# First feed-forward stage: up-projections of the middle groups moved to wide two-bank matmuls, with PSUM banks regrouped into pairs

A Trainium2 kernel in raw Bass, reviewed for correctness before it was run.

## The reference

~~~python
import math
import jax, jax.numpy as jnp
from jax import lax
import numpy as np
D_MODEL = 1024
BATCH = 1
SEQ = 256
DEPTH = 2
CHUNK = 64
N_MIXERS = 2
D_FF = 2816
PLE_DIM = 256
S5_GROUP = 16
S5_GROUPS = D_MODEL // S5_GROUP
S5_STATE = 64
SB_HEAD_DIM = 64
SB_HEADS = D_MODEL // SB_HEAD_DIM
Q_BLOCK = 128
N_A = (DEPTH + 1) // 2
N_B = DEPTH // 2
EPS = 1e-6
DT_MIN = 1e-3
DT_MAX = 1e-1
kernel_name = 'hybrid_s5_stickbreaking_macaron'
def rmsnorm(x, g):
    xf = x.astype(jnp.float32)
    y = xf * lax.rsqrt(jnp.mean(xf * xf, axis=-1, keepdims=True) + EPS)
    return (y * g.astype(jnp.float32)).astype(x.dtype)
def swiglu(x, w1, w3, w2):
    return (jax.nn.silu(x @ w1) * (x @ w3)) @ w2
def _cmul(ar, ai, br, bi):
    return ar * br - ai * bi, ar * bi + ai * br
def _s5_combine(e1, e2):
    a1r, a1i, b1r, b1i = e1
    a2r, a2i, b2r, b2i = e2
    ar, ai = _cmul(a2r, a2i, a1r, a1i)
    cr, ci = _cmul(a2r, a2i, b1r, b1i)
    return ar, ai, cr + b2r, ci + b2i
def s5_mixer(h, w_in, a_re, a_im, log_dt, b_re, b_im, c_re, c_im, d_skip, w_glu):
    bsz, seq_len, _ = h.shape
    f32 = jnp.float32
    u = h @ w_in
    ug = u.astype(f32).reshape(bsz, seq_len, S5_GROUPS, S5_GROUP)
    lam_re = jnp.minimum(a_re.astype(f32), -1e-4)
    lam_im = a_im.astype(f32)
    dt = jnp.exp(log_dt.astype(f32))[:, None]
    mag = jnp.exp(lam_re * dt)
    abar_re = mag * jnp.cos(lam_im * dt)
    abar_im = mag * jnp.sin(lam_im * dt)
    den = lam_re * lam_re + lam_im * lam_im
    nr = abar_re - 1.0
    ni = abar_im
    fr = (nr * lam_re + ni * lam_im) / den
    fi = (ni * lam_re - nr * lam_im) / den
    bre = b_re.astype(f32)
    bim = b_im.astype(f32)
    bbar_re = fr[..., None] * bre - fi[..., None] * bim
    bbar_im = fr[..., None] * bim + fi[..., None] * bre
    bu_re = jnp.einsum('blgh,gph->blgp', ug, bbar_re)
    bu_im = jnp.einsum('blgh,gph->blgp', ug, bbar_im)
    a_seq_re = jnp.broadcast_to(abar_re, (1, seq_len, S5_GROUPS, S5_STATE))
    a_seq_im = jnp.broadcast_to(abar_im, (1, seq_len, S5_GROUPS, S5_STATE))
    _, _, s_re, s_im = lax.associative_scan(
        _s5_combine, (a_seq_re, a_seq_im, bu_re, bu_im), axis=1)
    y = (jnp.einsum('blgp,ghp->blgh', s_re, c_re.astype(f32))
         - jnp.einsum('blgp,ghp->blgh', s_im, c_im.astype(f32)))
    y = y.reshape(bsz, seq_len, D_MODEL) + d_skip.astype(f32) * u.astype(f32)
    z = jax.nn.gelu(y).astype(h.dtype)
    z_out, z_gate = jnp.split(z @ w_glu, 2, axis=-1)
    return z_out * jax.nn.sigmoid(z_gate)
def stick_breaking_mixer(h, w_qkv, w_o):
    bsz, seq_len, _ = h.shape
    qkv = (h @ w_qkv).reshape(bsz, seq_len, 3, SB_HEADS, SB_HEAD_DIM)
    q = qkv[:, :, 0].transpose(0, 2, 1, 3)
    k = qkv[:, :, 1].transpose(0, 2, 1, 3)
    v = qkv[:, :, 2].transpose(0, 2, 1, 3)
    scale = SB_HEAD_DIM ** -0.5
    outs = []
    for blk in range(seq_len // Q_BLOCK):
        start = blk * Q_BLOCK
        end = start + Q_BLOCK
        qb = q[:, :, start:end]
        kb = k[:, :, :end]
        vb = v[:, :, :end]
        z = jnp.einsum('bhqd,bhkd->bhqk', qb, kb).astype(jnp.float32) * scale
        t_pos = start + jnp.arange(Q_BLOCK)[:, None]
        s_pos = jnp.arange(end)[None, :]
        strict = s_pos < t_pos
        log_keep = jnp.where(strict, jax.nn.log_sigmoid(-z), 0.0)
        later = lax.cumsum(log_keep, axis=3, reverse=True) - log_keep
        att = jnp.where(strict, jnp.exp(jax.nn.log_sigmoid(z) + later), 0.0)
        outs.append(jnp.einsum('bhqk,bhkd->bhqd', att.astype(vb.dtype), vb))
    o = jnp.concatenate(outs, axis=2).transpose(0, 2, 1, 3).reshape(bsz, seq_len, D_MODEL)
    return o @ w_o
def setup_inputs(seed: int = 0) -> dict:
    key = jax.random.key(seed)
    ks = jax.random.split(key, 32)
    f32 = jnp.float32
    nrm = lambda k, shape, s: jax.random.normal(k, shape, f32) * s
    gain = lambda k, shape: 1.0 + 0.02 * jax.random.normal(k, shape, f32)
    d_in = D_MODEL ** -0.5
    a_im0 = math.pi * jnp.arange(S5_STATE, dtype=f32)
    return {
        'x': jax.random.normal(ks[0], (BATCH, SEQ, D_MODEL), f32),
        'p': jax.random.normal(ks[1], (DEPTH, BATCH, SEQ, PLE_DIM), f32),
        'ffn1_norm': gain(ks[2], (DEPTH, D_MODEL)),
        'ffn1_w1': nrm(ks[3], (DEPTH, D_MODEL, D_FF), d_in),
        'ffn1_w3': nrm(ks[4], (DEPTH, D_MODEL, D_FF), d_in),
        'ffn1_w2': nrm(ks[5], (DEPTH, D_FF, D_MODEL), D_FF ** -0.5),
        'mix_norm': gain(ks[6], (DEPTH, D_MODEL)),
        'ffn2_norm': gain(ks[7], (DEPTH, D_MODEL)),
        'ffn2_w1': nrm(ks[8], (DEPTH, D_MODEL, D_FF), d_in),
        'ffn2_w3': nrm(ks[9], (DEPTH, D_MODEL, D_FF), d_in),
        'ffn2_w2': nrm(ks[10], (DEPTH, D_FF, D_MODEL), D_FF ** -0.5),
        'ple_norm': gain(ks[11], (DEPTH, D_MODEL)),
        'ple_proj': nrm(ks[12], (DEPTH, PLE_DIM, D_MODEL), PLE_DIM ** -0.5),
        'ple_gate': nrm(ks[13], (DEPTH, D_MODEL, D_MODEL), d_in),
        's5_w_in': nrm(ks[14], (N_A, D_MODEL, D_MODEL), d_in),
        's5_a_re': -0.5 + 0.01 * jax.random.normal(ks[15], (N_A, S5_GROUPS, S5_STATE), f32),
        's5_a_im': a_im0 + 0.01 * jax.random.normal(ks[16], (N_A, S5_GROUPS, S5_STATE), f32),
        's5_log_dt': jax.random.uniform(ks[17], (N_A, S5_GROUPS), f32,
                                        math.log(DT_MIN), math.log(DT_MAX)),
        's5_b_re': nrm(ks[18], (N_A, S5_GROUPS, S5_STATE, S5_GROUP), (2 * S5_GROUP) ** -0.5),
        's5_b_im': nrm(ks[19], (N_A, S5_GROUPS, S5_STATE, S5_GROUP), (2 * S5_GROUP) ** -0.5),
        's5_c_re': nrm(ks[20], (N_A, S5_GROUPS, S5_GROUP, S5_STATE), S5_STATE ** -0.5),
        's5_c_im': nrm(ks[21], (N_A, S5_GROUPS, S5_GROUP, S5_STATE), S5_STATE ** -0.5),
        's5_d': jax.random.normal(ks[22], (N_A, D_MODEL), f32),
        's5_w_glu': nrm(ks[23], (N_A, D_MODEL, 2 * D_MODEL), d_in),
        'sb_w_qkv': nrm(ks[24], (N_B, D_MODEL, 3 * D_MODEL), d_in),
        'sb_w_o': nrm(ks[25], (N_B, D_MODEL, D_MODEL), d_in),
        'final_norm': gain(ks[26], (D_MODEL,)),
    }
def reference(x, p, ffn1_norm, ffn1_w1, ffn1_w3, ffn1_w2, mix_norm, ffn2_norm,
              ffn2_w1, ffn2_w3, ffn2_w2, ple_norm, ple_proj, ple_gate,
              s5_w_in, s5_a_re, s5_a_im, s5_log_dt, s5_b_re, s5_b_im,
              s5_c_re, s5_c_im, s5_d, s5_w_glu, sb_w_qkv, sb_w_o, final_norm):
    h = x
    for i in range(DEPTH):
        h = h + 0.5 * swiglu(rmsnorm(h, ffn1_norm[i]), ffn1_w1[i], ffn1_w3[i], ffn1_w2[i])
        hn = rmsnorm(h, mix_norm[i])
        j = i // N_MIXERS
        if i % N_MIXERS == 0:
            m = s5_mixer(hn, s5_w_in[j], s5_a_re[j], s5_a_im[j], s5_log_dt[j],
                         s5_b_re[j], s5_b_im[j], s5_c_re[j], s5_c_im[j],
                         s5_d[j], s5_w_glu[j])
        else:
            m = stick_breaking_mixer(hn, sb_w_qkv[j], sb_w_o[j])
        h = h + m
        h = h + 0.5 * swiglu(rmsnorm(h, ffn2_norm[i]), ffn2_w1[i], ffn2_w3[i], ffn2_w2[i])
        gate = jax.nn.sigmoid(rmsnorm(h, ple_norm[i]) @ ple_gate[i])
        h = h + (p[i].astype(h.dtype) @ ple_proj[i]) * gate
    return rmsnorm(h, final_norm)
_drawn_inputs = setup_inputs
def setup_inputs(seed=0):
    import zlib
    import numpy as np
    out = dict(_drawn_inputs(seed))
    spreads = {}
    factors = {'ffn1_norm': 5.244,
     'mix_norm': 12.838,
     'ffn2_norm': 6.251,
     'ple_norm': 64.0,
     's5_a_re': 64.0,
     's5_b_re': 3.119,
     's5_b_im': 3.188,
     's5_c_re': 3.149,
     's5_c_im': 3.158,
     'final_norm': 7.837}
    for name, (base, spread) in spreads.items():
        noise = np.random.default_rng([zlib.crc32(name.encode()), seed]).standard_normal(out[name].shape)
        drawn = base * np.exp(spread * noise) if base else spread * noise
        out[name] = __import__('jax').numpy.asarray(drawn.astype(out[name].dtype))
    for name, factor in factors.items():
        out[name] = (out[name] * factor).astype(out[name].dtype)
    return out
~~~

## The kernel before

This version passed the check below.

Parts that the change does not touch are left out, as marked.

~~~python
from contextlib import ExitStack
import concourse.bass as bass
from concourse import mybir
F32 = mybir.dt.float32
F32R = mybir.dt.float32r
BF16 = mybir.dt.bfloat16
ALU = mybir.AluOpType
ACT = mybir.ActivationFunctionType
P = 128
EPS = 1e-6
HALF = [0, 0, 1, 0, 1, 0, 1, 0, 1, 0]
TURN = 6.28125, 0.0019354820251464844, -1.7484556e-07
ROUND = 12582912.0
class Stage:
    def __init__(self, kind, layer, index, first_chunk, operand, ffn, gates, ples):
        self.kind, self.layer = kind, layer
        self.v = index
        self.n0 = first_chunk
        self.u = operand
        self.f = ffn
        self.e = gates
        self.q = ples
CHUNKS = {"ffn1": 66, "ffn2": 66, "s5": 24, "attn": 32, "ple": 10, "final": 0}
SETS = {"ffn1": 1, "ffn2": 1, "s5": 2, "attn": 2, "ple": 1, "final": 0}
KINDS = [("ffn1", 0), ("s5", 0), ("ffn2", 0), ("ple", 0), ("ffn1", 1), ("attn", 1), ("ffn2", 1), ("ple", 1), ("final", 1)]
FFN_IN_TWO = 68
# ... lines 27 to 35 left out
def hybrid_trunk(nc, x, p, ffn1_norm, ffn1_w1, ffn1_w3, ffn1_w2, mix_norm, ffn2_norm, ffn2_w1, ffn2_w3, ffn2_w2,
                 ple_norm, ple_proj, ple_gate, s5_w_in, s5_a_re, s5_a_im, s5_log_dt, s5_b_re, s5_b_im,
                 s5_c_re, s5_c_im, s5_d, s5_w_glu, sb_w_qkv, sb_w_o, final_norm, out, kinds=KINDS):
    _, T, D = x.shape
    DFF = ffn1_w1.shape[2]
    KD = D // P
    TB = T // P
    NG = DFF // 256
    NB = KD // 2
    RING = 3
    stages, n_chunks = plan(kinds)
    NH, DH = 16, 64
    SCALE = DH ** -0.5
    MASKED = -1e30
    H, S = s5_b_re.shape[3], s5_b_re.shape[2]
    NQ = D // (2 * H)
    TAU, NC = 4, T // 4
    QG = 8
    STEPS = NH + 2
    DEPTH = 3
# ... lines 56 to 58 left out
    with ExitStack() as ctx:
# ... lines 60 to 70 left out
        def sem(name):
            return ctx.enter_context(nc.semaphore(name))
# ... lines 73 to 125 left out
        g_all = sb("g_all", [P, 2 * NG, 2, T], F32R, at=mixer)
        low_part = sb("low_part", [P, 2, 2, T], at=mixer + 16 * NG * T)
        kT = sb("kT", [P, KD, T], at=mixer)
        qT = sb("qT", [P, KD, T], at=mixer + 4 * KD * T)
        val = sb("val", [P, TB, D], at=mixer + 8 * KD * T)
        HW = T + P
        z_abs, z_exp, z_log, drop, att = (sb(name, [P, DEPTH, HW], at=mixer + 12 * KD * T + 4 * DEPTH * HW * i)
                                           for i, name in enumerate(("z_abs", "z_exp", "z_log", "drop", "att")))
        drop_both = sb("drop_both", [P, DEPTH, 2, HW], F32R, at=mixer + 12 * KD * T + 20 * DEPTH * HW)
        assert top[0] <= nc.sbuf_usable_end
        pairs = [ctx.enter_context(nc.psum_tensor(f"acc{b}", [P, 2, 2, T], F32)) for b in range(NB // 2)]
        acc = [pairs[b // 2][:, b % 2] for b in range(NB)]
        bank = [ctx.enter_context(nc.psum_tensor(f"bank{b}", [P, 2, T], F32)) for b in range(2)]
        stat = ctx.enter_context(nc.psum_tensor("stat", [P, 512], F32))
        misc = ctx.enter_context(nc.psum_tensor("misc", [P, 512], F32))
        raw_landed = [sem(f"raw_landed{s}") for s in range(RING)]
        hi_done, lo_done, pe_done = sem("hi_done"), sem("lo_done"), sem("pe_done")
        rows_landed = sem("rows_landed")
        first_gain_landed, gains_landed = sem("first_gain_landed"), sem("gains_landed")
        consts_ready = sem("consts_ready")
        ident_zeroed = sem("ident_zeroed")
        x_turned = sem("x_turned")
        p_landed = sem("p_landed")
        p_turned = sem("p_turned")
        p_hi_done, p_lo_done = sem("p_hi_done"), sem("p_lo_done")
        gate_taken, gate_ready, gated = sem("gate_taken"), sem("gate_ready"), sem("gated")
        masks_made = sem("masks_made")
# ... lines 153 to 185 left out
        squared = sem("squared")
        squares_used = sem("squares_used")
        sum_ready = sem("sum_ready")
        sum_col = sem("sum_col")
        mean_ready = sem("mean_ready")
        r_ready = sem("r_ready")
        diag_ready = sem("diag_ready")
        r_spread = sem("r_spread")
        r_row_ready = sem("r_row_ready")
        a_taken, b_taken = sem("a_taken"), sem("b_taken")
        low_copied, a_normed, down_summed = sem("low_copied"), sem("a_normed"), sem("down_summed")
        silu_done, prod_done = sem("silu_done"), sem("prod_done")
        g_hi_done, g_lo_done = sem("g_hi_done"), sem("g_lo_done")
        out_turned = sem("out_turned")
        out_rows = [sem("out_rows0"), sem("out_rows1")]
        stored = sem("stored")
        scaled = sem("scaled")
        def gain_col(st, k):
            i = (8 if st.kind == "final" else 2 * norm_of[st.kind] + st.layer) * KD + k
            return gain[:, i:i + 1]
        def a_chunk(w, half, col):
            return w[half * 512:(half + 1) * 512, col].rearrange("(k p) c -> p k c", p=P)
        def slot_a(buf, n):
            return buf[:, n % RING, :].rearrange("p (k c) -> p k c", k=4)
        GATE, OUT = 0, 1
        GLU = [(w, j, half) for half in range(2) for j in range(NB) for w in (GATE, OUT) if (w, j) != (OUT, NB - 1)] + \
              [(OUT, NB - 1, half) for half in range(2)]
        glu_bank = [[bank[0], bank[1], acc[2], stat], [acc[0], acc[1], acc[3], misc]]
        BETWEEN = {(3, 2): [("spread", 0)], (3, 3): [("in", 0, 0), ("in", 0, 1)],
# ... lines 215 to 223 left out
        DVE_WORK = {1: [("mean",)], 2: [("row",), ("place", 0)], 3: [("place", 1), ("back", 0)], 4: [("scan", 0)],
# ... lines 225 to 227 left out
        ACT_WORK = {2: [("place", 0)], 4: [("place", 1)], 6: [("place", 2), ("gelu", 0), ("high", 0)],
                    7: [("gelu", 1), ("place", 3), ("high", 1)], 10: [("gelu", 2), ("high", 2)], 13: [("gelu", 3), ("high", 3)]}
        def x_bank(g):
            return [acc[1].rearrange("p a t -> p (a t)"), acc[2].rearrange("p a t -> p (a t)")] if g == NB - 1 else \
                [acc[3].rearrange("p a t -> p (a t)"), misc[:, :]]
        y_bank = [stat, acc[0].rearrange("p a t -> p (a t)"), stat, misc]
        def c_half(b, i, e):
            t = acc[b].rearrange("p a t -> p (a t)").rearrange("p (q e h) -> p q e h", e=2, h=H)
            return c_in[S * e:S * e + S, i, 16 * b:16 * b + 16, :], t[S * i:S * i + S, :, e, :]
        z_set = [o.u + 1 for o in stages if o.kind == "s5"]
        def peeled(nxt):
            return 3 if nxt.kind == "s5" else 1
        PACE = [57, 59, 60, 61, 62, 63, 64]
        HALVES_AT = [(2, 5), (3, 2), (3, 6), (4, 4), (5, 2), (5, 6), (6, 4), (7, 2)]
        def block_at(c):
            i = c - (CHUNKS["ffn1"] - 4 - NQ // 2 + 1)
            return i if 0 <= i < NQ // 2 else None
        def block_rows(b, c):
            return within[b].rearrange("p (i c) x -> p i c x", c=4)[:, :, c, :]
        def operand(u, k):
            if u in z_set:
                return [z_ops[:, i, k // 2, k % 2, :] for i in range(2)]
            return op_hi[:, HALF[u], k, :], op_lo[:, HALF[u], k, :]
        OUT_ORDER = [(j, half) for half in range(2) for j in range(NB)]
        out_bank = [bank[0], bank[1], stat.rearrange("p (k t) -> p k t", k=2), misc.rearrange("p (k t) -> p k t", k=2)]
# ... lines 253 to 257 left out
        Z_BANKS = len(z_bank)
# ... lines 259 to 261 left out
        def _(sp):
            def load(n, slot, src, shape_k):
                if not isinstance(n, int) or n >= RING:
                    sp.wait_ge(lo_done, n - (RING - 1))
                dst = raw[:, slot, :]
                if shape_k:
                    dst = raw[:, slot, 0:src.shape[1] * src.shape[2]].rearrange("p (k c) -> p k c", k=src.shape[1])
                sp.dma_start(dst, src).then_inc(raw_landed[slot], 16)
            def load_s5_parameters():
                sp.dma_start(s5_rows[:, 0, :], s5_a_re[0].rearrange("(q e) p -> q (e p)", e=2)).then_inc(s5_landed, 16)
# ... lines 272 to 279 left out
            def load_ffn(st):
                w1, w3, w2 = (w[st.layer] for w in ffn_weights[st.kind])
                def pair(w, n, s, g):
                    for half in range(2):
                        load(n + half, (s + half) % RING, a_chunk(w, half, bass.ds(g * 256, 256)), True)
# ... lines 285 to 371 left out
        def _(pool):
# ... lines 373 to 410 left out
            def s5_parameters():
                lam_re, lam_im, dt, skip_col, decay_log, angle, mag, cos, sin, fr, fi, t0, t1, t2 = range(14)
                A, F, E = 14, 22, 0
# ... lines 414 to 488 left out
                def behind_low_parts(o_re, o_im, a_re, a_im, b_re, b_im, x, y):
                    pool.wait_ge(lo_done, PACE[0])
                    tt(x, a_re, b_re)
                    pool.wait_ge(lo_done, PACE[1])
                    tt(y, a_im, b_im)
                    pool.wait_ge(lo_done, PACE[2])
                    tt(o_re, x, y, ALU.subtract)
                    pool.wait_ge(lo_done, PACE[3])
                    tt(x, a_re, b_im)
                    pool.wait_ge(lo_done, PACE[4])
                    tt(y, a_im, b_re)
                    pool.wait_ge(lo_done, PACE[5])
                    tt(o_im, x, y, ALU.add)
                    pool.wait_ge(lo_done, PACE[6])
                n, cur, new = 1, fr, E
                while n < NC:
# ... lines 505 to 531 left out
        def _(act):
# ... lines 533 to 535 left out
            act.dma_start(gain_rows[8 * KD:9 * KD, :], final_norm.rearrange("(k p) -> k p", p=P))\
                .then_inc(gains_landed, 16)
            def split_hi(n, slot, uses, width=1024):
                act.wait_ge(raw_landed[slot], uses * 16)
                if not isinstance(n, int) or n >= RING:
                    act.wait_ge(pe_done, n - (RING - 1))
                act.activation(w_hi[:, slot, 0:width], raw[:, slot, 0:width], ACT.Copy).then_inc(hi_done, 1)
            def split(n, width=1024):
                if n < n_chunks:
# ... lines 545 to 550 left out
            def square(v, b):
                act.wait_ge(x_new, 4 * v + b + 1)
                if b >= 2 or v > 0:
                    act.wait_ge(squares_used, 4 * v + 2 * (b >= 2))
                act.activation(squares[:, b % 2], xT[:, 2 * b:2 * b + 2, :], ACT.Square).then_inc(squared, 1)
            def prep(v, u, banks=range(NB)):
                for b in banks:
                    if u is not None:
                        high_parts(v, u, b)
                    square(v, b)
            def ffn(st, nxt):
                n0, base = st.n0, NG * st.f
                def do_silu(g):
                    act.wait_ge(a_taken, base + g + 1)
                    if st.f or not isinstance(g, int) or g:
                        act.wait_ge(prod_done, base + g)
                    act.activation(silu[:, :, :], a_n[:, :, :], ACT.Silu).then_inc(silu_done, 1)
                def do_g_hi(g, half):
                    act.wait_ge(prod_done, base + g + 1)
                    act.activation(g_hi[:, half], prod[:, :, :], ACT.Copy).then_inc(g_hi_done, 1)
                split(n0 + 3)
                s5_take()
                split(n0 + 4)
                c_take(0)
                split(n0 + 5)
                s5_phasors()
# ... lines 577 to 586 left out
                        if (g, j) == (2, 3):
                            zero_state(0)
                        if (g, j) == (2, 6):
                            zero_state(1)
                        if (g, j) == (4, 2):
                            first_state()
                def group(g):
                    n = g * 6 + (n0 - 2)
                    part(n, 2, g)
                    do_g_hi(g - 1, 0)
                    part(n, 3, g)
                    part(n, 4, g)
                    if nxt.kind == "s5" and isinstance(g, int) and g == 1:
                        c_take(1)
                    part(n, 5, g)
                    do_silu(g)
                    part(n, 6, g)
                    if not isinstance(g, int) or g < NG - 1:
                        part(n, 7, g)
                if nxt.kind == "s5":
                    for g in range(1, NG - peeled(nxt)):
                        group(g)
                else:
                    with act.Fori(1, NG - peeled(nxt)) as g:
                        group(g)
                for g in range(NG - peeled(nxt), NG):
                    group(g)
                n = n0 + 6 * (NG - 1) - 2
                do_g_hi(NG - 1, 1)
                part(n, 7, NG - 1)
# ... lines 617 to 620 left out
            def ffn_in_two(st, nxt):
                n0, base = st.n0, NG * st.f
                def copy_low(h, n):
                    act.wait_ge(pe_done, n)
                    act.activation(low_part[:, h], pairs[h][:, :, 1, :], ACT.Copy).then_inc(low_copied, 1)
                for g in range(NG):
                    n = n0 + 4 * g
# ... lines 628 to 632 left out
                    act.wait_ge(a_normed, NG * (st.f - 1) + g + 1)
                    act.activation(silu[:, :, :], a_n[:, :, :], ACT.Silu).then_inc(silu_done, 1)
                    if g == 0 and nxt.kind == "ple":
                        p_high(nxt.q)
# ... lines 637 to 640 left out
                    split(n + 6)
                    act.wait_ge(prod_done, base + g + 1)
                    act.activation(g_all[:, 2 * g:2 * g + 2, 0, :], prod[:, :, :], ACT.Copy).then_inc(g_hi_done, 1)
                for d in range(24):
                    j = d // 6
# ... lines 646 to 657 left out
            def ple(st, nxt):
# ... lines 659 to 662 left out
                for j in range(groups):
                    act.wait_ge(gate_taken, 4 * st.q + j + 1)
                    if st.e or j:
                        act.wait_ge(gated, st.e + j)
                    act.activation(silu[:, :, :], a_n[:, :, :], ACT.Sigmoid).then_inc(gate_ready, 1)
                    if j < NB - 1:
                        split(st.n0 + 6 + 2 * j)
# ... lines 670 to 675 left out
            def last_tiles(st, nxt):
                j = NB - 1
                for m in range(2):
                    act.wait_ge(gate_taken, 4 * st.q + j + m + 1)
                    act.wait_ge(gated, st.e + j)
                    act.activation(silu[:, m, :], a_n[:, m, :], ACT.Sigmoid).then_inc(gate_ready, 1)
                act.wait_ge(squares_used, 4 * nxt.v + 2)
                for m in range(2):
                    act.wait_ge(x_new, 4 * nxt.v + j + m + 1)
                    act.activation(squares[:, j % 2, m], xT[:, 2 * j + m, :], ACT.Square).then_inc(squared, 1)
            def s5_in():
                act.wait_ge(s5_landed, 16 * 4)
                act.activation(s5_rows[:, 2, :].rearrange("q (e p) -> q e p", e=2),
                               dt_rows[:, :].unsqueeze(2).broadcast_to([NQ, 2, S]), ACT.Copy).then_inc(rows_spread, 1)
            def s5_take():
                act.wait_ge(s5_turned, 1)
                act.activation(small[:, 2, :], misc[:, P + NQ * 2:P + NQ * 3], ACT.Exp).then_inc(small_ready, 1)
                act.activation(small[:, 0:2, :].rearrange("p i q -> p (i q)"), misc[:, P:P + 2 * NQ], ACT.Copy)\
                    .then_inc(small_ready, 1)
                act.activation(small[:, 3, 0:KD], misc[:, P + NQ * 3:P + NQ * 3 + KD], ACT.Copy).then_inc(small_ready, 1)
            def c_take(b):
                act.wait_ge(c_turned, b + 1)
# ... lines 698 to 702 left out
            def zero_state(i):
                half = w_state_out[:, 1, 16 * i:16 * i + 16].rearrange("p q t e h -> p (q t e h)")
                act.activation(half.rearrange("p (n c) -> p n c", c=P), zeros_b[:, :].unsqueeze(1).broadcast_to([P, 20, P]),
                               ACT.Copy).then_inc(state_zeroed, 1)
            def first_state():
                act.wait_ge(state_zeroed, 4)
                act.wait_ge(c_ready, 2)
                for e in range(2):
                    r = slice(64 * e, 64 * e + 64)
                    for part in range(2):
                        act.activation(w_state_out[r, part, :, 0, e, :], c_in[r, part], ACT.Copy).then_inc(state_first, 1)
            def place_halves(i):
                act.wait_ge(dense_ready, 2 * i + 2)
# ... lines 716 to 883 left out
        def _(dve):
            def split_lo(n, slot, width=1024):
                dve.wait_ge(hi_done, n + 1)
                dve.tensor_tensor(w_lo[:, slot, 0:width], raw[:, slot, 0:width], w_hi[:, slot, 0:width].bitcast(F32),
                                  ALU.subtract).then_inc(lo_done, 1)
            def split(n, width=1024):
                if n < n_chunks:
# ... lines 891 to 900 left out
            def square_sums(v, b):
                dve.wait_ge(squared, 4 * v + b + 1)
                if b == 1:
                    if v:
                        dve.wait_ge(sum_col, v)
                    dve.tensor_tensor(square_sum[:, :, :], squares[:, 0], squares[:, 1], ALU.add).then_inc(squares_used, 2)
                    return
                dve.wait_ge(squares_used, 4 * v + b)
# ... lines 909 to 913 left out
            def stat_mean(v):
                dve.wait_ge(sum_col, v + 1)
                dve.tensor_scalar(mean_sq[:, :], stat[:, 0:TB], 1.0 / D, EPS, ALU.mult, ALU.add).then_inc(mean_ready, 1)
            def stat_diag(v):
                dve.wait_ge(r_ready, v + 1)
# ... lines 919 to 921 left out
            def stat_row(v):
                dve.wait_ge(r_spread, v + 1)
                dve.tensor_copy(r_row[:, :], stat[:, 256:256 + T]).then_inc(r_row_ready, 1)
            def residual_from_acc(v, u, f, n):
                dve.wait_ge(x_new, 4 * v)
# ... lines 927 to 945 left out
            def s5_angles():
                dve.wait_ge(small_ready, 3)
                link(dve.tensor_tensor(angle, lam_im, dt, ALU.mult), wait=False)
                link(dve.tensor_scalar(lam_re, lam_re, -1e-4, None, ALU.min))
# ... lines 950 to 966 left out
            def ffn(st, nxt):
                n0, base, v = st.n0, NG * st.f, st.v
                def take_a(n, g):
                    dve.wait_ge(pe_done, n + 1)
                    if st.f or not isinstance(g, int) or g:
                        dve.wait_ge(silu_done, base + g)
                    dve.tensor_tensor(a_n[:, :, :], bank[0][:, :, :], r_bc, ALU.mult).then_inc(a_taken, 1)
                def take_b(n, g):
                    dve.wait_ge(pe_done, n + 1)
                    dve.tensor_tensor(b_n[:, :, :], bank[1][:, :, :], r_bc, ALU.mult).then_inc(b_taken, 1)
                    dve.wait_ge(silu_done, base + g + 1)
                    dve.wait_ge(b_taken, base + g + 1)
                    if st.f or not isinstance(g, int) or g:
                        dve.wait_ge(g_hi_done, base + g)
                    dve.tensor_tensor(prod[:, :, :], silu[:, :, :], b_n[:, :, :], ALU.mult).then_inc(prod_done, 1)
                def do_g_lo(g, half):
                    dve.wait_ge(g_hi_done, base + g + 1)
                    dve.tensor_tensor(g_lo[:, half], prod[:, :, :], g_hi[:, half].bitcast(F32), ALU.subtract)\
                        .then_inc(g_lo_done, 1)
                split(n0 + 3)
                stat_mean(v)
                s5_angles()
                split(n0 + 4)
                stat_diag(v)
                s5_angles_reduced()
                stat_row(v)
                dve.wait_ge(r_row_ready, v + 1)
                take_a(n0 + 1, 0)
                s5_squares()
                s5_inverse()
                split(n0 + 5)
                take_b(n0 + 3, 0)
                def part(n, j):
                    split_lo(n + j, (n0 + j - 2) % RING)
                    if nxt.kind == "s5" and isinstance(n, int):
                        s5_blocks(n + j - 3 - n0)
                def group(g):
                    n = g * 6 + (n0 - 2)
                    part(n, 2)
                    do_g_lo(g - 1, 0)
                    part(n, 3)
                    part(n, 4)
                    take_a(n + 1, g)
                    part(n, 5)
                    if isinstance(g, int) and g == NG - 1:
                        take_b(n + 3, g)
                        part(n, 6)
                    else:
                        part(n, 6)
                        take_b(n + 3, g)
                        part(n, 7)
                with dve.Fori(1, NG - peeled(nxt)) as g:
                    group(g)
                for g in range(NG - peeled(nxt), NG):
                    group(g)
                n = n0 + 6 * (NG - 1) - 2
                do_g_lo(NG - 1, 1)
                part(n, 7)
                split(n + 8)
                residual_from_acc(nxt.v, nxt.u if nxt.kind != "final" else None, st.f, n + 9)
            def ffn_in_two(st, nxt):
                n0, base, v = st.n0, NG * st.f, st.v
                normed, summed = NG * (st.f - 1), NB * (st.f - 1)
                copied = (2 * NG + NB) * (st.f - 1)
                def sum_a(g):
                    dve.wait_ge(pe_done, n0 + 4 * g + 2)
                    dve.wait_ge(low_copied, copied + 2 * g + 1)
                    dve.wait_ge(silu_done, base + g)
                    dve.tensor_tensor(a_n[:, :, :], pairs[0][:, :, 0, :], low_part[:, 0], ALU.add).then_inc(a_taken, 1)
                def norm_a(g):
                    dve.wait_ge(a_taken, base + g + 1)
                    dve.tensor_tensor(a_n[:, :, :], a_n[:, :, :], r_bc, ALU.mult).then_inc(a_normed, 1)
                def take_b(g):
                    dve.wait_ge(pe_done, n0 + 4 * g + 4)
                    dve.wait_ge(low_copied, copied + 2 * g + 2)
                    dve.tensor_tensor(b_n[:, :, :], pairs[1][:, :, 0, :], low_part[:, 1], ALU.add).then_inc(b_taken, 1)
                    dve.wait_ge(silu_done, base + g + 1)
                    dve.wait_ge(b_taken, base + g + 1)
                    dve.wait_ge(g_hi_done, base + g)
                    dve.tensor_tensor(prod[:, :, :], silu[:, :, :], b_n[:, :, :], ALU.mult).then_inc(prod_done, 1)
                def low_g(g):
                    dve.wait_ge(g_hi_done, base + g + 1)
                    dve.tensor_tensor(g_all[:, 2 * g:2 * g + 2, 1, :], prod[:, :, :], g_all[:, 2 * g:2 * g + 2, 0, :].bitcast(F32),
                                      ALU.subtract).then_inc(g_lo_done, 1)
                def residual(j):
                    y, xj = pairs[j % 2], xT[:, 2 * j:2 * j + 2, :]
                    dve.wait_ge(pe_done, n0 + 50 + 6 * j)
                    dve.wait_ge(low_copied, copied + 2 * NG + j + 1)
                    dve.tensor_tensor(b_n[:, :, :], y[:, :, 0, :], low_part[:, j % 2], ALU.add).then_inc(down_summed, 1)
                    dve.wait_ge(down_summed, 2 * (summed + j) + 1)
                    dve.scalar_tensor_tensor(out=b_n[:, :, :], in0=b_n[:, :, :], scalar=0.5, in1=r_bc, op0=ALU.mult, op1=ALU.mult)\
                        .then_inc(down_summed, 1)
                    dve.wait_ge(down_summed, 2 * (summed + j) + 2)
                    dve.wait_ge(x_new, 4 * nxt.v)
                    dve.tensor_tensor(xj, xj, b_n[:, :, :], ALU.add).then_inc(x_new, 1)
                for g in range(NG):
                    n = n0 + 4 * g
# ... lines 1064 to 1071 left out
                    else:
# ... lines 1073 to 1076 left out
                        stat_row(v)
                        dve.wait_ge(r_row_ready, v + 1)
                        norm_a(g)
                    take_b(g)
# ... lines 1081 to 1100 left out
            def ple(st, nxt):
# ... lines 1102 to 1109 left out
                stat_row(st.v)
                dve.wait_ge(r_row_ready, st.v + 1)
                for j in range(NB - 1 if nxt.kind == "final" else NB):
                    dve.wait_ge(pe_done, n0 + 4 + 2 * j)
                    if st.e or j:
                        dve.wait_ge(gate_ready, st.e + j)
                    dve.tensor_tensor(a_n[:, :, :], ple_bank[j][:, :, :], r_bc, ALU.mult).then_inc(gate_taken, 1)
                    if j:
                        op_low(v, u, j - 1)
                    if j == 2:
                        square_sums(v, 1)
                    dve.wait_ge(gate_ready, st.e + j + 1)
                    dve.tensor_tensor(b_n[:, :, :], proj_bank[j][:, :, :], silu[:, :, :], ALU.mult).then_inc(gated, 1)
                    dve.wait_ge(gated, st.e + j + 1)
                    dve.wait_ge(x_new, 4 * v)
                    xj = xT[:, 2 * j:2 * j + 2, :]
                    dve.tensor_tensor(xj, xj, b_n[:, :, :], ALU.add).then_inc(x_new, 1)
                    if nxt.kind == "final" and j < NB - 2:
                        dve.wait_ge(x_new, 4 * v + j + 1)
# ... lines 1129 to 1183 left out
            def s5(st, nxt):
# ... lines 1185 to 1193 left out
                A, B, C, E = (t.rearrange("p a t -> p (a t)") for t in (a_n, b_n, silu, prod))
# ... lines 1195 to 1393 left out
        def _(pe):
# ... lines 1395 to 1653 left out
            def attention(st):
                n0, u = st.n0, st.u
                o_set[0] = u + 1
                for i in range(8):
                    n, half = n0 + i, i // 4
                    pe.wait_ge(lo_done, n + 1)
                    for kk in range(2):
                        k = 2 * (i % 4) + kk
# ... lines 1662 to 1670 left out
                        if kk == 1:
                            mm.then_inc(pe_done, 1)
                        if i == 3 and kk == 0:
                            stat_sum(st.v)
# ... lines 1675 to 1696 left out
                        out_part(3, range(2, 4))
                        out_part(4, range(2))
                    else:
                        out_part(4, range(2, 3))
                        middle(s)
                        out_part(5, range(3))
                    if 0 < s <= NH:
                        exponent(s - 1)
                out_part(4, range(3, 4))
                out_part(5, range(3, 4))
                out_part(6, range(4))
                out_part(7, range(4))
            def wide(h, m, wh, wl, x, first, last):
                pe.matmul(pairs[h][:, m].rearrange("p i t -> p (i t)"), wh, x.rearrange("p i t -> p (i t)"), start=first,
                          stop=False, skip_group_check=True)
                return pe.matmul(pairs[h][:, m, 0, :], wl, x[:, 0, :], start=False, stop=last, skip_group_check=True)
            def ffn_in_two(st, nxt):
                n0, base, v, u = st.n0, NG * st.f, st.v, st.u
                def up(n, h, half, ready=True, hooks={}):
                    slot = n % RING
                    pe.wait_ge(lo_done, n + 1)
                    for kk in range(4):
                        k = 4 * half + kk
                        if not ready:
                            pe.wait_ge(op_lo_done, KD * u + k + 1)
                        for m in range(2):
                            cols = slice((kk * 2 + m) * P, (kk * 2 + m + 1) * P)
                            mm = wide(h, m, w_hi[:, slot, cols], w_lo[:, slot, cols], op_both[:, HALF[u], k], k == 0, k == KD - 1)
                        if kk == 3:
                            mm.then_inc(pe_done, 1)
                        if k in hooks:
                            hooks[k]()
                pe.wait_ge(x_new, 4 * v + 2)
                for g in range(NG):
                    n = n0 + 4 * g
                    if g:
                        pe.wait_ge(a_taken, base + g)
                    for half in range(2):
                        up(n + half, 0, half, ready=g > 0)
                    if g == 0:
# ... lines 1737 to 1744 left out
                    else:
                        pe.wait_ge(b_taken, base + g)
                        for half in range(2):
                            up(n + 2 + half, 1, half)
                for j in range(NB):
                    h = j % 2
                    if j < 2:
                        pe.wait_ge((a_taken, b_taken)[h], base + NG)
                    else:
                        pe.wait_ge(down_summed, 2 * (NB * (st.f - 1) + j - 2) + 1)
                    for c in range(6):
                        n = n0 + 44 + 6 * j + c
                        pe.wait_ge(lo_done, n + 1)
                        kks = range(4 if c < 5 else 2)
                        for kk in kks:
                            f = 4 * c + kk
                            if j == 0 and f % 2 == 0:
                                pe.wait_ge(g_lo_done, base + f // 2 + 1)
                            for m in range(2):
                                cols = slice((kk * 2 + m) * P, (kk * 2 + m + 1) * P)
                                mm = wide(h, m, w_hi[:, n % RING, cols], w_lo[:, n % RING, cols], g_all[:, f], f == 0,
                                          f == 2 * NG - 1)
                        mm.then_inc(pe_done, 1)
            def turn_p(q):
                pe.wait_ge(p_landed, 16 * (q + 1))
                pe.wait_ge(gain_ready, 2)
                for kt in range(2):
                    for tb in range(TB):
                        mm = pe.transpose(misc[:, kt * T + tb * P:kt * T + (tb + 1) * P],
                                          p_rows[:, tb, kt * P:(kt + 1) * P], ident[:, :])
                mm.then_inc(p_turned, 1)
            def ffn(st, nxt):
                n0, base, v, u = st.n0, NG * st.f, st.v, st.u
                def up(n, s, which, **kw):
                    for half in range(2):
                        chunk_a(n + half, (s + half) % RING, half, bank[which], u, **kw)
# ... lines 1781 to 1787 left out
                def down(n, s, half):
                    for j in range(2):
                        pe.wait_ge(lo_done, n + j + 1)
                        for m in range(KD):
                            mm = down_tile(s, m, j, half)
                        mm.then_inc(pe_done, 1)
                        behind(n + j)
                if st.v:
# ... lines 1796 to 1805 left out
                    for kt in range(2):
                        for tb in range(TB):
                            mm = pe.transpose(misc[:, kt * T + tb * P:kt * T + (tb + 1) * P],
                                              p_rows[:, tb, kt * P:(kt + 1) * P], ident[:, :])
                    mm.then_inc(p_turned, 1)
                if st.f:
                    pe.wait_ge(b_taken, base)
                if st.e:
                    pe.wait_ge(gate_ready, st.e - 2)
                    if st.q:
                        pe.wait_ge(gate_taken, 4 * st.q)
                up(n0 + 2, n0 + 2, 1, hooks={1: lambda: stat_sum(v), 5: lambda: stat_spread(v)})
                def whole(g, first=False):
                    n, s = g * 6 + (n0 - 2), n0 + 4
                    pe.wait_ge(a_taken, g + base)
                    up(n, s, 0)
                    pe.wait_ge(b_taken, g + base)
                    up(n + 2, s + 2, 1)
                    if first:
                        pe.wait_ge(c_ready, 2)
                        open_acc()
                    pe.wait_ge(g_lo_done, g + base)
                    down(n + 4, s + 4, 0)
                whole(1, True)
                with pe.Fori(2, NG - peeled(nxt)) as g:
                    whole(g)
                for g in range(NG - peeled(nxt), NG):
                    whole(g)
                n = n0 + 6 * (NG - 1) - 2
                pe.wait_ge(g_lo_done, base + NG)
                pe.wait_ge(lo_done, n + 8)
                for m in range(KD):
                    for j in range(2):
                        mm = down_tile(n + 6, m, j, 1)
                    if m % 2:
                        mm.then_inc(acc_done, 1)
                pe.matmul(bank[0][:, 0, 0:2], zeros_b[:, :], zeros_b[:, 0:2], start=True, stop=True).then_inc(pe_done, 2)
            pe.wait_ge(consts_ready, 5)
            def keep_warm(n):
# ... lines 1845 to 1848 left out
            def turn_gains(R):
                pe.transpose(misc[:, 0:R], gain_rows[0:R, :], ident[0:R, 0:R]).then_inc(gain_turned, 1)
            for k in range(KD):
                if k == 4:
# ... lines 1853 to 1897 left out
_INS = ['x', 'p', 'ffn1_norm', 'ffn1_w1', 'ffn1_w3', 'ffn1_w2', 'mix_norm', 'ffn2_norm', 'ffn2_w1', 'ffn2_w3',
        'ffn2_w2', 'ple_norm', 'ple_proj', 'ple_gate', 's5_w_in', 's5_a_re', 's5_a_im', 's5_log_dt', 's5_b_re',
        's5_b_im', 's5_c_re', 's5_c_im', 's5_d', 's5_w_glu', 'sb_w_qkv', 'sb_w_o', 'final_norm']
_OUTS = [((1, 256, 1024), 'float32')]
def kernel(**inputs):
# ... lines 1903 to 1908 left out
    for name in _INS:
        a = _np.ascontiguousarray(inputs[name])
        arrays[f"in_{name}_dram"] = a
        args.append(nc.dram_tensor(f"in_{name}_dram", a.shape, _mybir.dt.from_np(a.dtype), kind="ExternalInput").ap())
    for i, (shape, dtype) in enumerate(_OUTS):
        dt = _mybir.dt.from_np(_np.dtype(dtype))
        args.append(nc.dram_tensor(f"out_{i}_dram", shape, dt, kind="ExternalOutput").ap())
# ... lines 1916 to 1920 left out
~~~

## The change

For groups 2 to 7 of the first feed-forward stage, the high weight part is multiplied by the high and low operand halves in a single 512-column matmul, so each tile needs two matmuls instead of three. The gate product then fills `bank_pair`, and the other product fills `last_pair`, which is made of the former `stat` and `misc` banks. The Scalar engine copies the low halves into `squares`, and the Vector engine adds them to the high halves and scales by `r_bc`. The Vector loop is unrolled so that each group can choose its path, and the Tensor engine keeps its loop over the same range.

~~~diff
--- before.py
+++ after.py
@@ -134,11 +134,12 @@
         drop_both = sb("drop_both", [P, DEPTH, 2, HW], F32R, at=mixer + 12 * KD * T + 20 * DEPTH * HW)
         assert top[0] <= nc.sbuf_usable_end
         pairs = [ctx.enter_context(nc.psum_tensor(f"acc{b}", [P, 2, 2, T], F32)) for b in range(NB // 2)]
         acc = [pairs[b // 2][:, b % 2] for b in range(NB)]
-        bank = [ctx.enter_context(nc.psum_tensor(f"bank{b}", [P, 2, T], F32)) for b in range(2)]
-        stat = ctx.enter_context(nc.psum_tensor("stat", [P, 512], F32))
-        misc = ctx.enter_context(nc.psum_tensor("misc", [P, 512], F32))
+        bank_pair = ctx.enter_context(nc.psum_tensor("bank_pair", [P, 2, 2, T], F32))
+        bank = [bank_pair[:, b] for b in range(2)]
+        last_pair = ctx.enter_context(nc.psum_tensor("last_pair", [P, 2, 2, T], F32))
+        stat, misc = (last_pair[:, b].rearrange("p a t -> p (a t)") for b in range(2))
         raw_landed = [sem(f"raw_landed{s}") for s in range(RING)]
         hi_done, lo_done, pe_done = sem("hi_done"), sem("lo_done"), sem("pe_done")
         rows_landed = sem("rows_landed")
         first_gain_landed, gains_landed = sem("first_gain_landed"), sem("gains_landed")
@@ -194,8 +195,9 @@
         r_row_ready = sem("r_row_ready")
         a_taken, b_taken = sem("a_taken"), sem("b_taken")
         low_copied, a_normed, down_summed = sem("low_copied"), sem("a_normed"), sem("down_summed")
         silu_done, prod_done = sem("silu_done"), sem("prod_done")
+        first_low_copied, first_a_normed, first_b_summed = sem("first_low_copied"), sem("first_a_normed"), sem("first_b_summed")
         g_hi_done, g_lo_done = sem("g_hi_done"), sem("g_lo_done")
         out_turned = sem("out_turned")
         out_rows = [sem("out_rows0"), sem("out_rows1")]
         stored = sem("stored")
@@ -236,8 +238,9 @@
             return c_in[S * e:S * e + S, i, 16 * b:16 * b + 16, :], t[S * i:S * i + S, :, e, :]
         z_set = [o.u + 1 for o in stages if o.kind == "s5"]
         def peeled(nxt):
             return 3 if nxt.kind == "s5" else 1
+        WIDE_FROM, WIDE_TO = 2, 8
         PACE = [57, 59, 60, 61, 62, 63, 64]
         HALVES_AT = [(2, 5), (3, 2), (3, 6), (4, 4), (5, 2), (5, 6), (6, 4), (7, 2)]
         def block_at(c):
             i = c - (CHUNKS["ffn1"] - 4 - NQ // 2 + 1)
@@ -559,10 +562,18 @@
                         high_parts(v, u, b)
                     square(v, b)
             def ffn(st, nxt):
                 n0, base = st.n0, NG * st.f
+                def copy_low(g, which, n):
+                    act.wait_ge(pe_done, n)
+                    if g > WIDE_FROM:
+                        act.wait_ge((a_taken, b_taken)[which], g)
+                    act.activation(squares[:, which], (bank_pair, last_pair)[which][:, :, 1, :], ACT.Copy).then_inc(first_low_copied, 1)
                 def do_silu(g):
-                    act.wait_ge(a_taken, base + g + 1)
+                    if WIDE_FROM <= g < WIDE_TO:
+                        act.wait_ge(first_a_normed, g - WIDE_FROM + 1)
+                    else:
+                        act.wait_ge(a_taken, base + g + 1)
                     if st.f or not isinstance(g, int) or g:
                         act.wait_ge(prod_done, base + g)
                     act.activation(silu[:, :, :], a_n[:, :, :], ACT.Silu).then_inc(silu_done, 1)
                 def do_g_hi(g, half):
@@ -595,13 +606,17 @@
                     part(n, 2, g)
                     do_g_hi(g - 1, 0)
                     part(n, 3, g)
                     part(n, 4, g)
+                    if WIDE_FROM <= g < WIDE_TO:
+                        copy_low(g, 0, n + 2)
                     if nxt.kind == "s5" and isinstance(g, int) and g == 1:
                         c_take(1)
                     part(n, 5, g)
                     do_silu(g)
                     part(n, 6, g)
+                    if WIDE_FROM <= g < WIDE_TO:
+                        copy_low(g, 1, n + 4)
                     if not isinstance(g, int) or g < NG - 1:
                         part(n, 7, g)
                 if nxt.kind == "s5":
                     for g in range(1, NG - peeled(nxt)):
@@ -978,8 +993,25 @@
                     dve.wait_ge(b_taken, base + g + 1)
                     if st.f or not isinstance(g, int) or g:
                         dve.wait_ge(g_hi_done, base + g)
                     dve.tensor_tensor(prod[:, :, :], silu[:, :, :], b_n[:, :, :], ALU.mult).then_inc(prod_done, 1)
+                def sum_a(n, g):
+                    dve.wait_ge(pe_done, n + 1)
+                    dve.wait_ge(first_low_copied, 2 * (g - WIDE_FROM) + 1)
+                    dve.wait_ge(silu_done, base + g)
+                    dve.tensor_tensor(a_n[:, :, :], bank_pair[:, :, 0, :], squares[:, 0], ALU.add).then_inc(a_taken, 1)
+                    dve.wait_ge(a_taken, base + g + 1)
+                    dve.tensor_tensor(a_n[:, :, :], a_n[:, :, :], r_bc, ALU.mult).then_inc(first_a_normed, 1)
+                def sum_b(n, g):
+                    dve.wait_ge(pe_done, n + 1)
+                    dve.wait_ge(first_low_copied, 2 * (g - WIDE_FROM) + 2)
+                    dve.tensor_tensor(b_n[:, :, :], last_pair[:, :, 0, :], squares[:, 1], ALU.add).then_inc(b_taken, 1)
+                    dve.wait_ge(b_taken, base + g + 1)
+                    dve.tensor_tensor(b_n[:, :, :], b_n[:, :, :], r_bc, ALU.mult).then_inc(first_b_summed, 1)
+                    dve.wait_ge(silu_done, base + g + 1)
+                    dve.wait_ge(first_b_summed, g - WIDE_FROM + 1)
+                    dve.wait_ge(g_hi_done, base + g)
+                    dve.tensor_tensor(prod[:, :, :], silu[:, :, :], b_n[:, :, :], ALU.mult).then_inc(prod_done, 1)
                 def do_g_lo(g, half):
                     dve.wait_ge(g_hi_done, base + g + 1)
                     dve.tensor_tensor(g_lo[:, half], prod[:, :, :], g_hi[:, half].bitcast(F32), ALU.subtract)\
                         .then_inc(g_lo_done, 1)
@@ -1005,20 +1037,18 @@
                     part(n, 2)
                     do_g_lo(g - 1, 0)
                     part(n, 3)
                     part(n, 4)
-                    take_a(n + 1, g)
+                    (sum_a if WIDE_FROM <= g < WIDE_TO else take_a)(n + 1, g)
                     part(n, 5)
                     if isinstance(g, int) and g == NG - 1:
                         take_b(n + 3, g)
                         part(n, 6)
                     else:
                         part(n, 6)
-                        take_b(n + 3, g)
+                        (sum_b if WIDE_FROM <= g < WIDE_TO else take_b)(n + 3, g)
                         part(n, 7)
-                with dve.Fori(1, NG - peeled(nxt)) as g:
-                    group(g)
-                for g in range(NG - peeled(nxt), NG):
+                for g in range(1, NG):
                     group(g)
                 n = n0 + 6 * (NG - 1) - 2
                 do_g_lo(NG - 1, 1)
                 part(n, 7)
@@ -1705,12 +1735,12 @@
                 out_part(4, range(3, 4))
                 out_part(5, range(3, 4))
                 out_part(6, range(4))
                 out_part(7, range(4))
-            def wide(h, m, wh, wl, x, first, last):
-                pe.matmul(pairs[h][:, m].rearrange("p i t -> p (i t)"), wh, x.rearrange("p i t -> p (i t)"), start=first,
+            def wide(pair, m, wh, wl, x, first, last):
+                pe.matmul(pair[:, m].rearrange("p i t -> p (i t)"), wh, x.rearrange("p i t -> p (i t)"), start=first,
                           stop=False, skip_group_check=True)
-                return pe.matmul(pairs[h][:, m, 0, :], wl, x[:, 0, :], start=False, stop=last, skip_group_check=True)
+                return pe.matmul(pair[:, m, 0, :], wl, x[:, 0, :], start=False, stop=last, skip_group_check=True)
             def ffn_in_two(st, nxt):
                 n0, base, v, u = st.n0, NG * st.f, st.v, st.u
                 def up(n, h, half, ready=True, hooks={}):
                     slot = n % RING
@@ -1720,9 +1750,9 @@
                         if not ready:
                             pe.wait_ge(op_lo_done, KD * u + k + 1)
                         for m in range(2):
                             cols = slice((kk * 2 + m) * P, (kk * 2 + m + 1) * P)
-                            mm = wide(h, m, w_hi[:, slot, cols], w_lo[:, slot, cols], op_both[:, HALF[u], k], k == 0, k == KD - 1)
+                            mm = wide(pairs[h], m, w_hi[:, slot, cols], w_lo[:, slot, cols], op_both[:, HALF[u], k], k == 0, k == KD - 1)
                         if kk == 3:
                             mm.then_inc(pe_done, 1)
                         if k in hooks:
                             hooks[k]()
@@ -1761,9 +1791,9 @@
                             if j == 0 and f % 2 == 0:
                                 pe.wait_ge(g_lo_done, base + f // 2 + 1)
                             for m in range(2):
                                 cols = slice((kk * 2 + m) * P, (kk * 2 + m + 1) * P)
-                                mm = wide(h, m, w_hi[:, n % RING, cols], w_lo[:, n % RING, cols], g_all[:, f], f == 0,
+                                mm = wide(pairs[h], m, w_hi[:, n % RING, cols], w_lo[:, n % RING, cols], g_all[:, f], f == 0,
                                           f == 2 * NG - 1)
                         mm.then_inc(pe_done, 1)
             def turn_p(q):
                 pe.wait_ge(p_landed, 16 * (q + 1))
@@ -1814,23 +1844,43 @@
                     pe.wait_ge(gate_ready, st.e - 2)
                     if st.q:
                         pe.wait_ge(gate_taken, 4 * st.q)
                 up(n0 + 2, n0 + 2, 1, hooks={1: lambda: stat_sum(v), 5: lambda: stat_spread(v)})
-                def whole(g, first=False):
+                def up_wide(n, s, which):
+                    for half in range(2):
+                        slot = (s + half) % RING
+                        pe.wait_ge(lo_done, n + half + 1)
+                        for kk in range(4):
+                            k = 4 * half + kk
+                            for m in range(2):
+                                cols = slice((kk * 2 + m) * P, (kk * 2 + m + 1) * P)
+                                mm = wide((bank_pair, last_pair)[which], m, w_hi[:, slot, cols], w_lo[:, slot, cols],
+                                          op_both[:, HALF[u], k], k == 0, k == KD - 1)
+                        mm.then_inc(pe_done, 1)
+                def whole(g, first=False, wide=False):
                     n, s = g * 6 + (n0 - 2), n0 + 4
                     pe.wait_ge(a_taken, g + base)
-                    up(n, s, 0)
-                    pe.wait_ge(b_taken, g + base)
-                    up(n + 2, s + 2, 1)
+                    if wide:
+                        up_wide(n, s, 0)
+                        pe.wait_ge(b_taken, g + base)
+                        up_wide(n + 2, s + 2, 1)
+                    else:
+                        up(n, s, 0)
+                        pe.wait_ge(b_taken, g + base)
+                        up(n + 2, s + 2, 1)
                     if first:
                         pe.wait_ge(c_ready, 2)
                         open_acc()
                     pe.wait_ge(g_lo_done, g + base)
                     down(n + 4, s + 4, 0)
                 whole(1, True)
-                with pe.Fori(2, NG - peeled(nxt)) as g:
-                    whole(g)
-                for g in range(NG - peeled(nxt), NG):
+                pe.wait_ge(small_ready, 3)
+                pe.wait_ge(r_row_ready, v + 1)
+                pe.wait_ge(b_taken, WIDE_FROM)
+                with pe.Fori(WIDE_FROM, WIDE_TO) as g:
+                    whole(g, wide=True)
+                pe.wait_ge(b_taken, WIDE_TO)
+                for g in range(WIDE_TO, NG):
                     whole(g)
                 n = n0 + 6 * (NG - 1) - 2
                 pe.wait_ge(g_lo_done, base + NG)
                 pe.wait_ge(lo_done, n + 8)
~~~

## The check

The check is the build for the chip, then a run in the instruction-level simulator with its race detector on. The run must end, and the outputs must be finite and agree with the reference within bounds. The ways it can end:

A. it passes
B. a data race: two accesses to the same memory (SBUF, PSUM or DRAM) that nothing orders, a PSUM bank conflict among them
C. a semaphore race: a wait that different increments can meet, or an increment or clear that is not ordered with a wait and can change what the wait sees
D. deadlock or hang: instructions wait on each other for ever, whether the build finds the cycle, the simulator stops, or the run times out
E. NaN or inf turns up in an output or on the way
F. wrong values: finite, but they differ from the reference by more than the check allows
G. a read of memory that was never written or still holds another tile's data, or an access out of bounds
H. the build refuses the kernel: no space, an operand or instruction that the hardware rules do not allow, or a check of the builder such as low-precision accumulation
I. the chip stops the program with an error

## The review, before the run

**Scope.** `ffn` serves the stage with `st.f == 0`, since `ffn_in_two` counts from `st.f - 1`. Here base = 0, NG = 11 and `peeled` = 3, so the wide range 2..7 equals the old Tensor loop. ACT already runs Python integers when `nxt` is s5, so `WIDE_FROM <= g < WIDE_TO` never meets a loop register.

**Handover of stat and misc (least trusted).**
- Before group 2, PE waits `small_ready` 3, which covers the last ACT reads of `misc` in `s5_take`.
- It also waits `r_row_ready` v+1, which covers the last DVE read of `stat`.
- Gain transposes also land in `misc`, but they are issued at start-up. Their reader precedes either `s5_take` on ACT or `take_b(1)` on DVE.
- On the way out, `pe.wait_ge(b_taken, WIDE_TO)` requires group 7's `sum_b` read. That read itself follows ACT's copy through `first_low_copied`.
- The s5 blocks begin at chunk 47, inside group 8, after this wait.

**bank_pair.**
- Group 2 overwrites both old banks. `a_taken` 2 and `b_taken` 2 show that groups 0 and 1 were read.
- Inside the loop the next `a` waits `a_taken` g+1, incremented by an add that already waited for ACT's copy. ACT and DVE therefore never read the same bank together.
- While PE writes one pair, the readers use the other.

**Counts.**
- `up_wide` increments `pe_done` once per half, so a group still gives 4 + 2.
- With n = 6g−2, the `a` chunks end at n+2 and the `b` chunks at n+4. These match `copy_low(g, 0, n + 2)`, `copy_low(g, 1, n + 4)`, `sum_a(n + 1, g)` and `sum_b(n + 3, g)`.
- `first_low_copied` goes 1, 2, …, 12 in the order in which DVE waits for it.
- `a_taken` and `b_taken` still gain one per group, so later stages see the same totals.

**squares.**
- The slot is rewritten only after `a_taken` or `b_taken` reaches g, which means DVE read group g−1.
- At g = 2 the old norm sums finished before `a_taken` 1, which ACT has already waited for.
- The next norm's squares follow `prod_done` of group 7.
- Its declaration is hidden. It is indexed as `[P, 2, 2, T]`, and the copied half has shape `[P, 2, T]`.

**a_n, b_n, prod.**
- The in-place scalings wait `a_taken` or `b_taken` g+1.
- Silu waits `first_a_normed`.
- The product waits `first_b_summed`, `silu_done` and `g_hi_done`.
- The next write of `a_n` waits `silu_done` g.

**Deadlock.**
- ACT's `part(n, 4)` already needs `pe_done` n+2, so the first copy adds no new dependency.
- DVE runs `sum_a` after part 4 and before part 5. ACT's silu comes before its part 6.
- The extra wait for `b_taken` 2 needs group 1's chunks, the split of chunk 10, which itself waits `pe_done` 8, and ACT work that precedes it. No cycle was found.

**Unrolled DVE loop.** Integer n now reaches `s5_blocks` for g < 8. The largest argument is 40+7−3 = 44, while `block_at` starts at 47 and returns None below. The old code already passed 45 and 46.

**Names and shapes.**
- The `wide` parameter of `whole` does not shadow the function inside `up_wide`, whose enclosing scope is `ffn`.
- Weight columns `(kk * 2 + m) * P` match the k=4 by 256 slot layout.
- PSUM is 4 + 2 + 2 = 8 banks.
- `stat` and `misc` become access patterns, as `acc` already was, so slicing and `rearrange` hold.

**Accumulation bits.** Each m owns one whole bank. The Trainium skill's PSUM page says a first matmul clears bits across the whole 2 KiB bank, so the k == 0 matmul over 512 columns opens both halves cleanly. The second matmul adds only to half 0. A group checker might object that half 1 is never stopped, but `ffn_in_two` already does this on `pairs` with `skip_group_check=True`.

**Numerics.** The same three products are summed, with one extra fp32 add before scaling.

Chances: A 79%, B 7%, C 1%, D 3%, E 1%, F 3%, G 1%, H 5%, I 0%.
Forecast: A

## The result

The version passed the check. It also gave the right result on a Trainium2 chip.

## Why

The check passed and a Trainium2 chip gave the right result. What follows explains this from the printed code; no variant with a line removed was run.

**Entering the wide groups.** The old loop wrote only `bank[0]` for the gate product, so `a_taken` was enough. The wide gate product writes both halves of `bank_pair`, which includes the old `bank[1]`. `whole(2)` waits `a_taken` 2 before that write, but its own `b_taken` wait comes later, before `up_wide(n + 2, s + 2, 1)`. The line `pe.wait_ge(b_taken, WIDE_FROM)` before the loop closes this, since 2 means groups 0 and 1 were read by `take_b`. Without it PE could overwrite `bank[1]` while group 1 was still being read (not run). Inside the loop the question does not return, because the second product goes to `last_pair`.

**`stat` and `misc` as `last_pair`.** `r_row_ready` v+1 follows the copy in `stat_row` out of `stat`. `small_ready` 3 follows the three ACT reads of `misc` in `s5_take`.

**Leaving.** Group 8 starts at n = 46, with n0 = 0 for the first stage, and its gate chunks are 46 and 47. `block_at` first returns a block at 66 − 4 − 16 + 1 = 47. If the Tensor engine passes its own chunk number to `block_at`, as the call `behind(n + j)` suggests (its body is left out), that lies before the `b_taken` wait inside `whole(8)`. The line `pe.wait_ge(b_taken, WIDE_TO)` after the loop comes first, so `last_pair` has been read out for group 7 before the Tensor engine starts group 8. Which banks that work uses is in lines left out.

**ACT and DVE in one bank.** ACT copies `[:, :, 1, :]` and DVE adds `[:, :, 0, :]` of the same banks. `dve.wait_ge(first_low_copied, 2 * (g - WIDE_FROM) + 1)` and the `+ 2` form put the copy first. The copies come in the order gate, other, so the counts over six groups are 1 to 12 and each value has one meaning. Without these waits the low half could be read before it was copied. The two readers could also meet in one bank, which the Trainium skill's PSUM page lists as a collision even for reads.

**Two-step sums.** `a_taken` now fires after the add, before the scaling by `r_bc`. PE needs only that point, because the scaling does not touch PSUM. Silu needs the scaled value and waits `first_a_normed`; the product waits `first_b_summed`. If Silu had kept waiting for `a_taken`, it could have read `a_n` during the scaling.

**`squares`.** For g > 2 ACT waits `a_taken` or `b_taken` g, the read of group g−1. At g = 2 the earlier norm reads come before `take_a` of group 0 on DVE, and ACT waited for a later `a_taken` count, 2, in `do_silu(1)`.

**Progress.** `copy_low(g, 0, n + 2)` stands after `part(n, 4)`, and `copy_low(g, 1, n + 4)` after `part(n, 6)`. With RING 3, splitting chunk n+4 or n+6 in `split_hi` already needs `pe_done` n+2 or n+4, so the `pe_done` waits in `copy_low` add nothing, provided ACT's `part` splits chunk n + j as the Vector engine's does (its body is left out).

**Numbers.** Half 0 holds wh·x_hi + wl·x_hi and half 1 holds wh·x_lo. The k = 0 matmul with `start` covers the whole 512-column bank. A start on the 256-column matmul would have cleared the bits of the other half as well.

**Loops.** The range test needs a Python integer. DVE was unrolled, ACT already was for this stage, and PE passes a constant `wide=True`.

**Not settled.** Other uses of `misc`, such as the transposes of `p_rows` and of the gains, have their readers or their position in lines left out. That they do not clash with the wide groups rests on the passing run.

## On a chip

This version was also right on a chip, so little stays open for these inputs. In general a simulator pass leaves open the exact timing. The skill's PSUM page reports that colliding readers can get wrong data near the edge of an overlap without any error, and the semaphore order in the code excludes that here.

## The review in hindsight

The forecast was right. What decided it was closing both ends of the bank handover with counts: "`a_taken` 2 and `b_taken` 2 show that groups 0 and 1 were read", and on the way out the wait for `b_taken` 8 set against the first block at chunk 47. The order of the twelve `first_low_copied` increments then settled the sharing of a bank between ACT and DVE.

There is one real gap. The paragraph on `misc` treats `s5_take` and the gain transposes but not the transposes of `p_rows` into `misc`, which are printed in `ffn` of the Tensor engine and in `turn_p`. The new waits name neither `p_hi_done` nor `p_lo_done`. Whether that code runs in the first stage depends on a line left out, so it deserved a mention as open.

The review was right that the declaration of `squares` is hidden; the indexing it relied on is printed, for example `squares[:, j % 2, m]` in `last_tiles`.

## What to carry to other kernels

When an accumulator grows from one PSUM bank to two, list every earlier user of each bank it takes over, and check the wait on the first trip and after the last one; the waits inside the loop may cover only the old layout. When one step becomes an add and a scaling, give the bank's release and the finished value separate semaphores or separate counts of one, and check that each waiter uses the right one. When two engines drain halves of one bank, look for a wait that puts one after the other, even if both only read.
